# Sliding-window attention pipeline: order of the output-projection (down) matmuls and residual adds at the first step of each KV group, on PE and DVE, with the matching PSUM-reuse wait

A Trainium2 kernel in raw Bass, reviewed for correctness before it was run.

## The reference

~~~python
import math
import jax
import jax.numpy as jnp
from jax import lax
import numpy as np
D_MODEL = 1024
BATCH = 1
SEQ = 1024
DEPTH = 2
N_MIXERS = 3
D_FF = 4 * D_MODEL
NORM_EPS = 1e-6
ROPE_THETA = 10000.0
OUT_SCALE = 0.5
RET_HEADS = 4
RET_DK = D_MODEL // RET_HEADS
RET_DV = 2 * RET_DK
RET_QK = RET_HEADS * RET_DK
RET_V = RET_HEADS * RET_DV
RET_CHUNK = 128
SWA_HEADS = 16
SWA_KV_HEADS = 4
SWA_HEAD_DIM = D_MODEL // SWA_HEADS
SWA_GROUP = SWA_HEADS // SWA_KV_HEADS
SWA_WINDOW = 128
GDN_QK_HEADS = 8
GDN_V_HEADS = 16
GDN_HEAD_DIM = 128
GDN_QK = GDN_QK_HEADS * GDN_HEAD_DIM
GDN_V = GDN_V_HEADS * GDN_HEAD_DIM
GDN_CONV_DIM = 2 * GDN_QK + GDN_V
GDN_CONV = 4
GDN_CHUNK = 64
N_RET = (DEPTH + N_MIXERS - 1) // N_MIXERS
N_SWA = (DEPTH + N_MIXERS - 2) // N_MIXERS
N_GDN = (DEPTH + N_MIXERS - 3) // N_MIXERS
kernel_name = "hybrid_retention_swa_gdn_trunk"
def rmsnorm(x, gain):
    xf = x.astype(jnp.float32)
    y = xf * lax.rsqrt(jnp.mean(xf * xf, axis=-1, keepdims=True) + NORM_EPS)
    return (y * gain.astype(jnp.float32)).astype(x.dtype)
def l2norm(x):
    xf = x.astype(jnp.float32)
    return xf * lax.rsqrt(jnp.sum(xf * xf, axis=-1, keepdims=True) + NORM_EPS)
def rope(x, positions):
    d = x.shape[-1]
    inv_freq = ROPE_THETA ** (-jnp.arange(0, d, 2, dtype=jnp.float32) / d)
    ang = positions.astype(jnp.float32)[:, :, None, None] * inv_freq
    cos, sin = jnp.cos(ang), jnp.sin(ang)
    xf = x.astype(jnp.float32)
    x1, x2 = xf[..., : d // 2], xf[..., d // 2:]
    return jnp.concatenate([x1 * cos - x2 * sin, x2 * cos + x1 * sin], axis=-1).astype(x.dtype)
def retention(h, positions, w_in, w_out):
    b, s, _ = h.shape
    c = RET_CHUNK
    n = s // c
    nh = RET_HEADS
    q, k, v, g = jnp.split(h @ w_in, [RET_QK, 2 * RET_QK, 2 * RET_QK + RET_V], axis=-1)
    q = rope(q.reshape(b, s, nh, RET_DK), positions)
    k = rope(k.reshape(b, s, nh, RET_DK), positions)
    def chunks(t):
        return t.astype(jnp.float32).reshape(b, n, c, nh, -1).transpose(0, 3, 1, 2, 4)
    qc = chunks(q)
    kc = chunks(k) * (RET_DK ** -0.5)
    vc = chunks(v.reshape(b, s, nh, RET_DV))
    log_gamma = jnp.log1p(-(2.0 ** (-5.0 - jnp.arange(nh, dtype=jnp.float32))))
    idx = jnp.arange(c, dtype=jnp.float32)
    diff = idx[:, None] - idx[None, :]
    causal = diff >= 0
    dmat = jnp.where(causal, jnp.exp(log_gamma[:, None, None] * jnp.where(causal, diff, 0.0)), 0.0)
    scores = jnp.einsum("bhncd,bhnsd->bhncs", qc, kc) * dmat[None, :, None]
    o_intra = jnp.einsum("bhncs,bhnse->bhnce", scores, vc)
    q_decay = jnp.exp(log_gamma[:, None] * (idx + 1.0))[None, :, :, None]
    k_decay = jnp.exp(log_gamma[:, None] * (c - 1.0 - idx))[None, :, :, None]
    chunk_decay = jnp.exp(log_gamma * c)[None, :, None, None]
    def step(state, inp):
        q_n, k_n, v_n = inp
        o = jnp.einsum("bhcd,bhde->bhce", q_n * q_decay, state)
        state = state * chunk_decay + jnp.einsum("bhcd,bhce->bhde", k_n * k_decay, v_n)
        return state, o
    state0 = jnp.zeros((b, nh, RET_DK, RET_DV), jnp.float32)
    lead = lambda t: jnp.moveaxis(t, 2, 0)
    _, o_cross = lax.scan(step, state0, (lead(qc), lead(kc), lead(vc)))
    o = o_intra + jnp.moveaxis(o_cross, 0, 2)
    o = o.transpose(0, 2, 3, 1, 4).reshape(b, s, nh, RET_DV)
    mu = jnp.mean(o, axis=-1, keepdims=True)
    var = jnp.mean(jnp.square(o - mu), axis=-1, keepdims=True)
    o = (o - mu) * lax.rsqrt(var + NORM_EPS)
    y = o.reshape(b, s, RET_V) * jax.nn.silu(g.astype(jnp.float32))
    return y.astype(h.dtype) @ w_out
def sliding_window_attention(h, positions, w_in, q_gain, k_gain, sinks, w_out):
    b, s, _ = h.shape
    w = SWA_WINDOW
    n = s // w
    dh = SWA_HEAD_DIM
    q, k, v = jnp.split(h @ w_in, [SWA_HEADS * dh, (SWA_HEADS + SWA_KV_HEADS) * dh], axis=-1)
    q = rope(rmsnorm(q.reshape(b, s, SWA_HEADS, dh), q_gain), positions)
    k = rope(rmsnorm(k.reshape(b, s, SWA_KV_HEADS, dh), k_gain), positions)
    qb = q.reshape(b, n, w, SWA_KV_HEADS, SWA_GROUP, dh)
    def with_prev(t):
        tb = t.reshape(b, n, w, SWA_KV_HEADS, dh)
        prev = jnp.pad(tb[:, :-1], ((0, 0), (1, 0), (0, 0), (0, 0), (0, 0)))
        return jnp.concatenate([prev, tb], axis=2)
    kb = with_prev(k)
    vb = with_prev(v.reshape(b, s, SWA_KV_HEADS, dh))
    scores = jnp.einsum("bnqkgd,bnskd->bnkgqs", qb, kb).astype(jnp.float32) * (dh ** -0.5)
    qpos = w + jnp.arange(w)
    kpos = jnp.arange(2 * w)
    rel = qpos[:, None] - kpos[None, :]
    band = (rel >= 0) & (rel < w)
    has_prev = (jnp.arange(n)[:, None, None] > 0) | (kpos[None, None, :] >= w)
    mask = (band[None] & has_prev)[None, :, None, None]
    scores = jnp.where(mask, scores, -jnp.inf)
    sink = jnp.broadcast_to(
        sinks.astype(jnp.float32).reshape(SWA_KV_HEADS, SWA_GROUP)[None, None, :, :, None, None],
        scores.shape[:-1] + (1,))
    probs = jax.nn.softmax(jnp.concatenate([scores, sink], axis=-1), axis=-1)[..., :-1]
    o = jnp.einsum("bnkgqs,bnskd->bnqkgd", probs.astype(vb.dtype), vb)
    return o.reshape(b, s, SWA_HEADS * dh) @ w_out
def causal_depthwise_conv(x, w):
    ch = x.shape[-1]
    return lax.conv_general_dilated(
        x, w[:, None, :].astype(x.dtype), window_strides=(1,), padding=[(GDN_CONV - 1, 0)],
        dimension_numbers=("NWC", "WIO", "NWC"), feature_group_count=ch)
def chunk_gated_delta_rule(q, k, v, g, beta):
    b, s, nh, dk = q.shape
    dv = v.shape[-1]
    c = GDN_CHUNK
    n = s // c
    def chunks(t):
        return t.astype(jnp.float32).reshape(b, n, c, nh, -1).transpose(0, 3, 1, 2, 4)
    q, k, v = chunks(q), chunks(k), chunks(v)
    g = chunks(g[..., None])[..., 0]
    beta = chunks(beta[..., None])[..., 0]
    g = jnp.cumsum(g, axis=-1)
    tril = jnp.tril(jnp.ones((c, c), dtype=bool))
    strict = jnp.tril(jnp.ones((c, c), dtype=bool), -1)
    decay = jnp.exp(jnp.where(tril, g[..., :, None] - g[..., None, :], -jnp.inf))
    k_beta = k * beta[..., None]
    lower = jnp.where(strict, jnp.einsum("bhncd,bhnsd->bhncs", k_beta, k) * decay, 0.0)
    eye = jnp.eye(c, dtype=jnp.float32)
    t_inv = lax.linalg.triangular_solve(lower + eye, jnp.broadcast_to(eye, lower.shape),
                                        left_side=True, lower=True, unit_diagonal=True)
    u = jnp.einsum("bhncs,bhnse->bhnce", t_inv, v * beta[..., None])
    wk = jnp.einsum("bhncs,bhnsd->bhncd", t_inv, k_beta * jnp.exp(g)[..., None])
    attn = jnp.einsum("bhncd,bhnsd->bhncs", q, k) * decay
    q_in = q * jnp.exp(g)[..., None]
    g_last = g[..., -1]
    k_out = k * jnp.exp(g_last[..., None] - g)[..., None]
    def step(state, inp):
        u_n, w_n, q_n, a_n, k_n, gl_n = inp
        v_new = u_n - jnp.einsum("bhcd,bhde->bhce", w_n, state)
        o = jnp.einsum("bhcd,bhde->bhce", q_n, state) + jnp.einsum("bhcs,bhse->bhce", a_n, v_new)
        state = state * jnp.exp(gl_n)[..., None, None] + jnp.einsum("bhcd,bhce->bhde", k_n, v_new)
        return state, o
    lead = lambda t: jnp.moveaxis(t, 2, 0)
    state0 = jnp.zeros((b, nh, dk, dv), jnp.float32)
    _, o = lax.scan(step, state0, (lead(u), lead(wk), lead(q_in), lead(attn), lead(k_out), lead(g_last)))
    return o.transpose(1, 0, 3, 2, 4).reshape(b, s, nh, dv)
def gated_deltanet(h, w_in, conv_w, a_log, dt_bias, out_gain, w_out):
    b, s, _ = h.shape
    dh = GDN_HEAD_DIM
    qkv, z, beta_logit, a = jnp.split(
        h @ w_in, [GDN_CONV_DIM, GDN_CONV_DIM + GDN_V, GDN_CONV_DIM + GDN_V + GDN_V_HEADS], axis=-1)
    qkv = jax.nn.silu(causal_depthwise_conv(qkv, conv_w))
    q, k, v = jnp.split(qkv, [GDN_QK, 2 * GDN_QK], axis=-1)
    rep = GDN_V_HEADS // GDN_QK_HEADS
    q = jnp.repeat(l2norm(q.reshape(b, s, GDN_QK_HEADS, dh)) * (dh ** -0.5), rep, axis=2)
    k = jnp.repeat(l2norm(k.reshape(b, s, GDN_QK_HEADS, dh)), rep, axis=2)
    v = v.reshape(b, s, GDN_V_HEADS, dh)
    beta = jax.nn.sigmoid(beta_logit.astype(jnp.float32))
    g = -jnp.exp(a_log.astype(jnp.float32)) * jax.nn.softplus(a.astype(jnp.float32) + dt_bias.astype(jnp.float32))
    o = chunk_gated_delta_rule(q, k, v, g, beta)
    o = rmsnorm(o, out_gain) * jax.nn.silu(z.reshape(b, s, GDN_V_HEADS, dh).astype(jnp.float32))
    return o.reshape(b, s, GDN_V).astype(h.dtype) @ w_out
def squared_relu_mlp(h, w_up, w_down):
    return jnp.square(jax.nn.relu(h @ w_up)) @ w_down
def setup_inputs(seed: int = 0) -> dict:
    key = jax.random.key(seed)
    ks = jax.random.split(key, 20)
    def normal(k, shape, scale):
        return jax.random.normal(k, shape, jnp.float32) * scale
    def gain(k, shape):
        return 1.0 + 0.1 * jax.random.normal(k, shape, jnp.float32)
    x = normal(ks[0], (BATCH, SEQ, D_MODEL), 1.0)
    offsets = jax.random.randint(ks[1], (BATCH, 1), 0, SEQ, dtype=jnp.int32)
    positions = (offsets + jnp.arange(SEQ, dtype=jnp.int32)[None, :]).astype(jnp.int32)
    norm_mix = gain(ks[2], (DEPTH, D_MODEL))
    norm_mlp = gain(ks[3], (DEPTH, D_MODEL))
    w_up = normal(ks[4], (DEPTH, D_MODEL, D_FF), D_MODEL ** -0.5)
    w_down = normal(ks[5], (DEPTH, D_FF, D_MODEL), OUT_SCALE * D_FF ** -0.5)
    ret_w_in = normal(ks[6], (N_RET, D_MODEL, 2 * RET_QK + 2 * RET_V), D_MODEL ** -0.5)
    ret_w_out = normal(ks[7], (N_RET, RET_V, D_MODEL), OUT_SCALE * RET_V ** -0.5)
    swa_w_in = normal(ks[8], (N_SWA, D_MODEL, (SWA_HEADS + 2 * SWA_KV_HEADS) * SWA_HEAD_DIM), D_MODEL ** -0.5)
    swa_q_gain = gain(ks[9], (N_SWA, SWA_HEAD_DIM))
    swa_k_gain = gain(ks[10], (N_SWA, SWA_HEAD_DIM))
    swa_sinks = normal(ks[11], (N_SWA, SWA_HEADS), 0.5)
    swa_w_out = normal(ks[12], (N_SWA, SWA_HEADS * SWA_HEAD_DIM, D_MODEL), OUT_SCALE * (SWA_HEADS * SWA_HEAD_DIM) ** -0.5)
    gdn_w_in = normal(ks[13], (N_GDN, D_MODEL, GDN_CONV_DIM + GDN_V + 2 * GDN_V_HEADS), D_MODEL ** -0.5)
    gdn_conv_w = normal(ks[14], (N_GDN, GDN_CONV, GDN_CONV_DIM), GDN_CONV ** -0.5)
    gdn_a_log = jnp.log(jax.random.uniform(ks[15], (N_GDN, GDN_V_HEADS), jnp.float32, minval=1.0, maxval=16.0))
    dt = jnp.exp(jax.random.uniform(ks[16], (N_GDN, GDN_V_HEADS), jnp.float32,
                                    minval=math.log(1e-3), maxval=math.log(1e-1)))
    gdn_dt_bias = dt + jnp.log(-jnp.expm1(-dt))
    gdn_out_gain = gain(ks[17], (N_GDN, GDN_HEAD_DIM))
    gdn_w_out = normal(ks[18], (N_GDN, GDN_V, D_MODEL), OUT_SCALE * GDN_V ** -0.5)
    return {
        "x": x, "positions": positions,
        "norm_mix": norm_mix, "norm_mlp": norm_mlp, "w_up": w_up, "w_down": w_down,
        "ret_w_in": ret_w_in, "ret_w_out": ret_w_out,
        "swa_w_in": swa_w_in, "swa_q_gain": swa_q_gain, "swa_k_gain": swa_k_gain,
        "swa_sinks": swa_sinks, "swa_w_out": swa_w_out,
        "gdn_w_in": gdn_w_in, "gdn_conv_w": gdn_conv_w, "gdn_a_log": gdn_a_log,
        "gdn_dt_bias": gdn_dt_bias, "gdn_out_gain": gdn_out_gain, "gdn_w_out": gdn_w_out,
    }
def reference(x, positions, norm_mix, norm_mlp, w_up, w_down, ret_w_in, ret_w_out,
              swa_w_in, swa_q_gain, swa_k_gain, swa_sinks, swa_w_out,
              gdn_w_in, gdn_conv_w, gdn_a_log, gdn_dt_bias, gdn_out_gain, gdn_w_out):
    for i in range(DEPTH):
        m, j = i % N_MIXERS, i // N_MIXERS
        h = rmsnorm(x, norm_mix[i])
        if m == 0:
            y = retention(h, positions, ret_w_in[j], ret_w_out[j])
        elif m == 1:
            y = sliding_window_attention(h, positions, swa_w_in[j], swa_q_gain[j], swa_k_gain[j],
                                         swa_sinks[j], swa_w_out[j])
        else:
            y = gated_deltanet(h, gdn_w_in[j], gdn_conv_w[j], gdn_a_log[j], gdn_dt_bias[j],
                               gdn_out_gain[j], gdn_w_out[j])
        x = x + y.astype(x.dtype)
        h = rmsnorm(x, norm_mlp[i])
        x = x + squared_relu_mlp(h, w_up[i], w_down[i]).astype(x.dtype)
    return x
_drawn_inputs = setup_inputs
def setup_inputs(seed=0):
    import zlib
    import numpy as np
    out = dict(_drawn_inputs(seed))
    spreads = {}
    factors = {'swa_q_gain': 8.0, 'swa_k_gain': 8.0, 'swa_sinks': 200.0}
    for name, (base, spread) in spreads.items():
        noise = np.random.default_rng([zlib.crc32(name.encode()), seed]).standard_normal(out[name].shape)
        drawn = base * np.exp(spread * noise) if base else spread * noise
        out[name] = jnp.asarray(drawn.astype(out[name].dtype))
    for name, factor in factors.items():
        out[name] = (out[name] * factor).astype(out[name].dtype)
    return out
~~~

## The kernel before

This version passed the check below.

Parts that the change does not touch are left out, as marked.

~~~python
import math
from contextlib import ExitStack
import concourse.bass as bass
from concourse import mybir
F32 = mybir.dt.float32
F32R = mybir.dt.float32r
I32 = mybir.dt.int32
ALU = mybir.AluOpType
ACT = mybir.ActivationFunctionType
AX = mybir.AxisListType
P = 128
D = 1024
S = 1024
KT = D // P
TT = S // P
HALF = 512
EPS = 1e-6
D_FF = 4 * D
PIECE = 1024
RING = 4
HEADS = 4
DK = D // HEADS
DV = 2 * DK
CH = P
NCH = S // CH
SW_HEADS = 16
SW_KV = 4
SW_DH = 64
SW_GQ = (SW_HEADS // SW_KV) * SW_DH
SW_COLS = SW_GQ + 2 * SW_DH
SW_NH = SW_GQ // SW_DH + 1
THETA = 10000.0
RET_GROUPS = HEADS * DV // 256
MLP_GROUPS = D_FF // 256
RET_PIECES = 12
SW_PIECES = 8
PC_OUT = RET_PIECES * HEADS
PC_M0 = PC_OUT + 4 * RET_GROUPS
PC_SW = PC_M0 + 4 * MLP_GROUPS
PC_M1 = PC_SW + SW_PIECES * SW_KV
DG_M0 = RET_GROUPS
DG_SW = DG_M0 + MLP_GROUPS
DG_M1 = DG_SW + SW_KV
RSQ = 9
TWO_PI = 2.0 * math.pi
# ... lines 46 to 48 left out
PI_IN = 3.1415925
NEG = -1e30
NU = TT + 3
ROUND = 12582912.0
def wait(eng, sem, value):
    if isinstance(value, int) and value <= 0:
        return
    eng.wait_ge(sem, value)
def trunk(nc, x_in, positions, norm_mix, norm_mlp, w_up, w_down, ret_in, ret_out, sw_in, q_gain,
          k_gain, sinks, sw_out, c_ident, c_causal, c_mask, c_head, c_freq, c_freq_row, out, y_dram):
    ctx = ExitStack()
    with ctx:
        def sb(name, shape, dt=F32, stack=ctx):
            return stack.enter_context(nc.sbuf_tensor(name, shape, dt))
        def sem(name):
            return ctx.enter_context(nc.semaphore(name))
# ... lines 65 to 169 left out
        ps = ctx.enter_context(nc.psum_tensor("ps", [P, 8, HALF], F32))
        BT = ((6, 7), (6, 7), (6, 7), (2, 3))
        BU = (4, 5)
        BD = (0, 1, 2, 3)
        BV, BG, BK, BSC, BO, BST, BY = 0, 1, 2, 3, 4, 5, 7
        SA, SB, SS, SP_, SO = 0, 1, 2, 4, 6
        BDS = (7, 1)
# ... lines 177 to 228 left out
        down_mm = sem("down_mm")
        x_add = sem("x_add")
        up_mm = sem("up_mm")
        relu_s = sem("relu_s")
# ... lines 233 to 305 left out
        def product(pe, bank, pairs, halfway=None):
            last = None
            for i, (ah, al, bh, bl) in enumerate(pairs):
                if halfway and 2 * i == len(pairs):
                    halfway()
                pe.matmul(bank, ah, bh, start=(i == 0), stop=False)
# ... lines 312 to 366 left out
        def norm_dve(dve, n, u, behind=()):
            lows = norm_lows(dve, n, u - 3) if u >= 3 else []
            if u < TT and u % 2:
                norm_rstd(dve, n, u, lows)
                lows = []
# ... lines 372 to 386 left out
        def norm_pe(pe, n, t):
# ... lines 388 to 390 left out
            else:
                pe.wait_ge(n_scaled, k - TT + 1)
            if n == 3 and t == 0:
                pe.wait_ge(sw_masked, 2 * TT * SW_KV)
            for q in range(2):
# ... lines 396 to 418 left out
        def down_half(pe, g, t, c, b=0, banks=BD):
            nb = len(banks)
            wait(pe, x_add, 16 * g + 2 * t + c + 1 - nb)
            product(pe, ps[:, banks[(2 * t + c) % nb], :],
                    [(aT_hi[b][:, k, t * P:(t + 1) * P], aT_lo[b][:, k, t * P:(t + 1) * P],
# ... lines 424 to 428 left out
        def add_half(dve, g, t, c, banks=BD):
            dve.wait_ge(down_mm, 16 * g + 2 * t + c + 1)
            xs = x[:, t, c * HALF:(c + 1) * HALF]
            dve.tensor_tensor(xs, ps[:, banks[(2 * t + c) % len(banks)], :], xs, ALU.add).then_inc(x_add, 1)
        def add_tile(dve, g, t, banks=BD):
            for c in range(2):
                add_half(dve, g, t, c, banks)
        def last_group_dve(dve, g, n, lo):
            add_tile(dve, g, 0)
            for u in range(NU):
                more = [lambda c=c: add_half(dve, g, u + 1, c) for c in range(2)] if u + 1 < TT else []
                norm_dve(dve, n, u, more)
                lo(u)
        def x_final(eng, g):
            return lambda t: eng.wait_ge(x_add, 16 * g + 2 * t + 2)
        def mlp_up(pe, u, i, halfway=None):
            half, f = i // 2, i % 2
# ... lines 446 to 450 left out
        LAST_TR = {1: {(1, 0): TT - 2, (1, 1): TT - 1}, 3: {(0, 1): TT - 3, (1, 0): TT - 2, (1, 1): TT - 1}}
        def mlp_pe(pe, g, u0, dg0, pc0, n, tile_done):
            pe.wait_ge(w_lo, pc0 + 4 * g + 2)
            for i in range(4):
                if isinstance(g, int) and g == 0:
                    if i == 0:
                        pe.wait_ge(n_sq, TT * (n + 1))
# ... lines 458 to 518 left out
        MLP_LAST = MLP_GROUPS - 1
# ... lines 520 to 533 left out
        def mlp_dve_all(dve, u0, dg0, pc0, last_adds):
            def adds(g):
                for t in range(TT):
                    add_tile(dve, dg0 + g, t)
                    if t == 1:
                        mlp_up_lo(dve, g + 1, pc0)
# ... lines 540 to 553 left out
        def qk_pair(pe, h, i, between=None):
# ... lines 555 to 564 left out
            for a in range(2):
# ... lines 566 to 568 left out
                last = product(pe, ps[:, 2 * (i % 2) + a, :],
                               [(wh[:, k, :], wl[:, k, :], hT_hi[:, k, half * HALF:(half + 1) * HALF],
                                 hT_lo[:, k, half * HALF:(half + 1) * HALF]) for k in range(KT)],
                               between and between[2 * a])
                if a == 1:
                    last.then_inc(qk_mm, 1)
# ... lines 575 to 797 left out
        def head_dve(dve, h, last):
# ... lines 799 to 801 left out
            for i in range(4):
                rope_dve(dve, h, i)
                for j in range(2):
                    m = 4 + 2 * i + j
                    if isinstance(h, int) and h == 0 and m == 4:
                        dve.wait_ge(w_lo, 4)
                    hi, lo, jj = (wv_hi, wv_lo, m - 4) if m < 8 else (wqg_hi, wqg_lo, m - 8)
# ... lines 809 to 826 left out
            dst = y_dram[bass.ds(DV * h, DV), n * P:(n + 1) * P].rearrange("(j p) n -> p j n", p=P)
            sp.dma_start(dst, yT.rearrange("p (j n) -> p j n", n=P)).then_inc(yT_out, 16)
        def head_sp(sp, h, last):
            for j in range(8):
                c = 2 * D + (j // 4) * HEADS * DV
                load_piece(sp, 0, h, RET_PIECES, 4 + j,
                           ret_w[:, 2 * (j % 4):2 * (j % 4) + 2, bass.ds(c + DV * h, DV)], DV)
            for n in range(NCH):
                if n == 4 and not last:
                    qk_sp(sp, h + 1)
                if n == 4 and last:
                    sp.wait_ge(yT_out, 16 * NCH * (HEADS - 1))
                    out_sp(sp, 0)
                if n < NCH - 1:
                    yT_sp(sp, h, n)
        ret_o = ret_out[0].rearrange("(k p) n -> p k n", p=P)
        y_k = y_dram.rearrange("(k p) n -> p k n", p=P)
        def out_sp(sp, g):
            for j in range(2):
                load_piece(sp, PC_OUT, g, 4, j, y_k[:, bass.ds(2 * g + j, 1), :], D)
            for j in range(2):
                load_piece(sp, PC_OUT, g, 4, 2 + j, ret_o[:, bass.ds(2 * g + j, 1), :], D)
        def out_act(act, g, b):
            if isinstance(g, int) and g == 0:
                act.wait_ge(g_mm, NCH * HEADS)
            elif isinstance(g, int) and g == 1:
                act.wait_ge(yt_mm, NCH * HEADS)
            else:
                act.wait_ge(down_mm, 16 * (g - 1))
            for j in range(2):
                split_hi(act, PC_OUT, g, 4, j, aT_hi[b][:, j, :])
            for j in range(2):
                split_hi(act, PC_OUT, g, 4, 2 + j, wd_hi[b][:, j, :])
        def out_lo(dve, g, b, j):
            if j < 2:
                split_lo(dve, PC_OUT, g, 4, j, aT_lo[b][:, j, :], aT_hi[b][:, j, :])
            else:
                split_lo(dve, PC_OUT, g, 4, j, wd_lo[b][:, j - 2, :], wd_hi[b][:, j - 2, :])
        def out_dve(dve, g, b):
            for t in range(TT):
                add_tile(dve, g, t)
                if t % 2 == 0:
                    out_lo(dve, g + 1, 1 - b, t // 2)
        def out_pe(pe, g, b, tile_done=None):
            pe.wait_ge(w_lo, PC_OUT + 4 * g + 4)
            for t in range(TT):
                down_tile(pe, g, t, b)
                if tile_done:
                    tile_done(t)
        sw_w = sw_in[0].rearrange("(k p) n -> p k n", p=P)
        sw_o = sw_out[0].rearrange("(k p) n -> p k n", p=P)
        KC = SW_HEADS * SW_DH
        VC = KC + SW_KV * SW_DH
        def sw_sp_in(sp, g):
            for j in range(2):
                load_piece(sp, PC_SW, g, SW_PIECES, j, sw_w[:, :, bass.ds(SW_GQ * g + j * P, P)], P)
            for j in range(2):
                m = PC_SW + SW_PIECES * g + 2 + j
                wait(sp, w_lo, m - RING + 1)
                apart(sp)
                c = KC if j == 0 else VC
                dst = raw[:, 2 + j, 0:KT * SW_DH].rearrange("p (k n) -> p k n", n=SW_DH)
                sp.dma_start(dst, sw_w[:, :, bass.ds(c + SW_DH * g, SW_DH)]).then_inc(raw_in[2 + j], 16)
        def sw_sp_out(sp, g):
            for j in range(4):
                m = PC_SW + SW_PIECES * g + 4 + j
                wait(sp, w_lo, m - RING + 1)
                apart(sp)
                src = sw_o[:, bass.ds(2 * g + j // 2, 1), (j % 2) * HALF:(j % 2 + 1) * HALF]
                dst = raw[:, j, 0:HALF].rearrange("p (k n) -> p k n", n=HALF)
                sp.dma_start(dst, src).then_inc(raw_in[j], 16)
        def sw_piece(j):
            if j < 2:
                return (raw[:, j, :].rearrange("p (k n) -> p k n", n=P),
                        ws_hi[:, :, j * P:(j + 1) * P], ws_lo[:, :, j * P:(j + 1) * P])
            if j < 4:
                c = SW_GQ + (j - 2) * SW_DH
                return (raw[:, j, 0:KT * SW_DH].rearrange("p (k n) -> p k n", n=SW_DH),
                        ws_hi[:, :, c:c + SW_DH], ws_lo[:, :, c:c + SW_DH])
            k, c = (j - 4) // 2, (j % 2) * HALF
            return raw[:, j - 4, 0:HALF], wd_hi[0][:, k, c:c + HALF], wd_lo[0][:, k, c:c + HALF]
        def sw_split_hi(act, g, j):
            arrived(act, PC_SW, g, SW_PIECES, j)
            src, hi, _ = sw_piece(j)
            act.activation(hi, src, ACT.Copy).then_inc(w_hi, 1)
        def sw_split_lo(dve, g, j):
            dve.wait_ge(w_hi, PC_SW + SW_PIECES * g + j + 1)
            src, hi, lo = sw_piece(j)
            dve.tensor_tensor(lo, src, hi.bitcast(F32), ALU.subtract).then_inc(w_lo, 1)
        def a_pe(pe, g, t):
            i = TT * g + t
            if t == 0:
                pe.wait_ge(w_lo, PC_SW + SW_PIECES * g + 4)
                if isinstance(g, int) and g == 0:
                    pe.wait_ge(x_add, 16 * DG_SW)
            if isinstance(g, int) and g == 0:
                hT_ready(pe, 2, min(t, TT - 1))
            wait(pe, sw_vlo, i)
            product(pe, ps[:, SA, 0:SW_COLS],
                    [(hT_hi[:, k, t * P:(t + 1) * P], hT_lo[:, k, t * P:(t + 1) * P], ws_hi[:, k, :], ws_lo[:, k, :])
                     for k in range(KT)]).then_inc(a_mm, 1)
        def b_pe(pe, g, t):
            i = TT * g + t
            pe.wait_ge(sw_radd, i + 1)
            wait(pe, sw_qlo, 2 * i)
            wait(pe, x_add, 16 * DG_SW + 2 * (i - 2))
            krf = kr[:, :, :].rearrange("p a d -> p (a d)")
            for j in range(2):
                pe.transpose(ps[:, SB, j * P:(j + 1) * P], qr[:, j * P:(j + 1) * P], ident[:])
            pe.transpose(ps[:, SB, 2 * P:3 * P], krf[:, SW_DH:3 * SW_DH], ident[:])
            pe.transpose(ps[:, SB, 3 * P:4 * P], krf[:, 0:2 * SW_DH], ident[:]).then_inc(b_mm, 1)
        def c_pe(pe, g, t):
            i = TT * g + t
            pe.wait_ge(sw_qlo, 2 * (i + 1))
            for j in range(2):
                wait(pe, sw_masked, 2 * (i - 1) + j + 1)
                product(pe, ps[:, SS + j, :],
                        [(qT_hi[:, j, :], qT_lo[:, j, :], kT_hi[:].rearrange("p e s n -> p (e s n)"),
                          kT_lo[:].rearrange("p e s n -> p (e s n)"))]).then_inc(c_mm, 1)
        def d_pe(pe, g, t):
            i = TT * g + t
            pe.wait_ge(sw_prob, 2 * (i + 1))
            for s in range(2):
                wait(pe, sw_plo, 2 * (i - 1) + s + 1)
                for hh in range(4):
                    last = pe.transpose(ps[:, SP_ + s, hh * P:(hh + 1) * P], prob[:, hh, s, :], ident[:])
                last.then_inc(d_mm, 1)
        def e_pe(pe, g, t):
            i = TT * g + t
            pe.wait_ge(sw_plo, 2 * (i + 1))
            wait(pe, sw_olo, i)
            if isinstance(g, int) and i == 0:
                hT_ready(pe, 2, TT - 1)
            pairs = []
            for s in range(2):
                vs = t % 4 if t % 2 == s else (t - 1) % 4
                for odd in range(2):
                    c = slice(2 * SW_DH * vs + SW_DH * (1 - odd), 2 * SW_DH * vs + SW_DH * (3 - odd))
                    pairs.append((vp_hi[:, c], vp_lo[:, c], pT_hi[:, s, odd::2, :], pT_lo[:, s, odd::2, :]))
            product(pe, ps[:, SO, 0:2 * P].rearrange("p (j n) -> p j n", n=P), pairs).then_inc(e_mm, 1)
        def f_pe(pe, g, t, c):
            i = TT * g + t
            if c == 0:
                pe.wait_ge(sw_olo, i + 1)
                if t == 0:
                    pe.wait_ge(w_lo, PC_SW + SW_PIECES * g + 8)
            down_half(pe, DG_SW + g, t, c, 0, BDS)
        def v_cols(t):
            c = SW_DH * (2 * (t % 4) + 1)
            return slice(c, c + SW_DH)
        def sq_act(act, g, t):
            i = TT * g + t
            act.wait_ge(a_mm, i + 1)
            wait(act, sw_rcos, i)
            wait(act, sw_rsin, i)
            act.activation(qkn, ps[:, SA, 0:SW_NH * SW_DH].rearrange("p (a d) -> p a d", d=SW_DH),
                           ACT.Square).then_inc(sw_sq, 1)
        def copy_act(act, g, t):
            i = TT * g + t
            wait(act, sw_norm, i)
            act.activation(qk_raw[:], ps[:, SA, 0:SW_NH * SW_DH].rearrange("p (a d) -> p a d", d=SW_DH),
                           ACT.Copy).then_inc(sw_raw, 1)
            wait(act, e_mm, i - 2)
            act.activation(vp_hi[:, v_cols(t)], ps[:, SA, SW_GQ + SW_DH:SW_COLS],
                           ACT.Copy).then_inc(sw_vhi, 1)
        def prob_act(act, g, t):
            i = TT * g + t
            act.wait_ge(sw_den, 2 * (i + 1))
            for hh in (2, 3):
                last = act.activation(prob[:, hh, :, :], prob[:, hh, :, :], ACT.Copy, scale=rden[:, hh:hh + 1])
            last.then_inc(sw_prob, 1)
        def qkT_act(act, g, t):
            i = TT * g + t
            act.wait_ge(b_mm, i + 1)
            wait(act, c_mm, 2 * i)
            tr = ps[:, SB, :].rearrange("p (j n) -> p j n", n=P)
            act.activation(qT_hi[:], tr[:, 0:2, :], ACT.Copy).then_inc(sw_qhi, 1)
            act.activation(kT_hi[:, :, t % 2, :], tr[:, 2:4, :], ACT.Copy).then_inc(sw_qhi, 1)
        def pT_act(act, g, t):
            i = TT * g + t
            for s in range(2):
                act.wait_ge(d_mm, 2 * i + s + 1)
                wait(act, e_mm, i)
                act.activation(pT_hi[:, s, :, :], ps[:, SP_ + s, :].rearrange("p (j n) -> p j n", n=P),
                               ACT.Copy).then_inc(sw_phi, 1)
        def exp_act(act, g, t):
            i = TT * g + t
            act.wait_ge(sw_max, 5 * (i + 1))
            wait(act, sw_den, 2 * i)
            for hh in range(4):
                act.activation(prob[:, hh, :, :], prob[:, hh, :, :], ACT.Exp, bias=nmax[:, hh:hh + 1],
                               accum_out=ssum[:, hh:hh + 1]).then_inc(sw_exp, 1)
            act.activation(esink[:], sdif[:], ACT.Exp).then_inc(sw_exp, 1)
        def oT_act(act, g, t):
            i = TT * g + t
            act.wait_ge(e_mm, i + 1)
            wait(act, down_mm, 16 * (DG_SW + g - 1) + 2 * t + 2)
            act.activation(aT_hi[0][:, :, t * P:(t + 1) * P], ps[:, SO, 0:2 * P].rearrange("p (j n) -> p j n", n=P),
                           ACT.Copy).then_inc(sw_ohi, 1)
        def qkT_dve(dve, g, t):
            i = TT * g + t
            tr = ps[:, SB, :].rearrange("p (j n) -> p j n", n=P)
            dve.wait_ge(sw_qhi, 2 * i + 2)
            dve.tensor_tensor(qT_lo[:], tr[:, 0:2, :], qT_hi[:].bitcast(F32), ALU.subtract).then_inc(sw_qlo, 1)
            dve.tensor_tensor(kT_lo[:, :, t % 2, :], tr[:, 2:4, :], kT_hi[:, :, t % 2, :].bitcast(F32),
                              ALU.subtract).then_inc(sw_qlo, 1)
        def pT_dve(dve, g, t, s):
            i = TT * g + t
            dve.wait_ge(sw_phi, 2 * i + s + 1)
            dve.tensor_tensor(pT_lo[:, s, :, :], ps[:, SP_ + s, :].rearrange("p (j n) -> p j n", n=P),
                              pT_hi[:, s, :, :].bitcast(F32), ALU.subtract).then_inc(sw_plo, 1)
# ... lines 1038 to 1098 left out
            q4 = qr.rearrange("p (a e d) -> p a e d", e=2, d=h)
            k3 = kr[:, 1, :].rearrange("p (e d) -> p e d", e=2)
            pool.tensor_tensor(q4, x4[:, 0:nq], coss[:, t, :].unsqueeze(1).unsqueeze(1).to_broadcast([P, nq, 2, h]),
                               ALU.mult)
            pool.tensor_tensor(k3, x4[:, nq], coss[:, t, :].unsqueeze(1).to_broadcast([P, 2, h]),
                               ALU.mult).then_inc(sw_rcos, 1)
            pool.wait_ge(sw_rcos, i + 1)
            pool.wait_ge(sw_rsin, i + 1)
            s4 = rope_s.rearrange("p a (e d) -> p a e d", e=2)
            pool.tensor_tensor(q4[:, :, 0, :], q4[:, :, 0, :], s4[:, 0:nq, 1, :], ALU.subtract)
            pool.tensor_tensor(q4[:, :, 1, :], q4[:, :, 1, :], s4[:, 0:nq, 0, :], ALU.add)
            pool.tensor_tensor(k3[:, 0, :], k3[:, 0, :], s4[:, nq, 1, :], ALU.subtract)
            pool.tensor_tensor(k3[:, 1, :], k3[:, 1, :], s4[:, nq, 0, :], ALU.add).then_inc(sw_radd, 1)
        def prob_dve(dve, g, t):
            i = TT * g + t
            dve.wait_ge(sw_den, 2 * (i + 1))
            half = prob[:, 0:2, :, :].rearrange("p h s n -> p h (s n)")
            dve.tensor_tensor(half, half, rden[:, 0:2].unsqueeze(2).to_broadcast([P, 2, 2 * P]),
                               ALU.mult).then_inc(sw_prob, 1)
        def oT_dve(dve, g, t):
            i = TT * g + t
            dve.wait_ge(sw_ohi, i + 1)
            dve.tensor_tensor(aT_lo[0][:, :, t * P:(t + 1) * P], ps[:, SO, 0:2 * P].rearrange("p (j n) -> p j n", n=P),
                              aT_hi[0][:, :, t * P:(t + 1) * P].bitcast(F32), ALU.subtract).then_inc(sw_olo, 1)
        def drain_pe(pe, s, at):
            if (s, at) == (TT, "end"):
                norm_pe(pe, 3, 0)
            if (s, at) == (TT + 1, "D"):
                norm_pe(pe, 3, 1)
            if (s, at) == (TT + 1, "end"):
                norm_pe(pe, 3, 2)
            if (s, at) == (TT + 2, "end"):
                norm_pe(pe, 3, 3)
                norm_pe(pe, 3, 4)
        def drain_act(act, s, at):
            ready = x_final(act, DG_M1 - 1)
            if (s, at) == (TT - 1, "pT"):
                act.wait_ge(a_mm, TT * SW_KV)
                for t in range(4):
                    norm_sq(act, 3, t, ready)
            if (s, at) == (TT, "pT"):
                norm_scale(act, 3, 0)
                norm_scale(act, 3, 1)
            if (s, at) == (TT, "oT"):
                norm_hi(act, 3, 0)
            if (s, at) == (TT + 1, "pT"):
                norm_hi(act, 3, 1)
                norm_scale(act, 3, 2)
                norm_sq(act, 3, 4, ready)
            if (s, at) == (TT + 1, "oT"):
                norm_hi(act, 3, 2)
                norm_scale(act, 3, 3)
                norm_sq(act, 3, 5, ready)
                act.wait_ge(e_mm, TT * SW_KV)
                mlp_up_hi(act, 0, PC_M1, (0,))
                norm_hi(act, 3, 3)
                mlp_up_hi(act, 0, PC_M1, (1,))
                norm_scale(act, 3, 4)
                norm_sq(act, 3, 6, ready)
                norm_sq(act, 3, 7, ready)
                norm_hi(act, 3, 4)
                norm_scale(act, 3, 5)
                norm_scale(act, 3, 6)
                norm_hi(act, 3, 5)
                norm_scale(act, 3, 7)
                norm_hi(act, 3, 6)
                norm_hi(act, 3, 7)
        def drain_dve(dve, s, at):
            def lows(*tiles):
                for t in tiles:
                    for low in norm_lows(dve, 3, t):
                        low()
            if (s, at) == (TT - 1, "end"):
                norm_rstd(dve, 3, 1)
            if (s, at) == (TT, "pT"):
                norm_rstd(dve, 3, 3)
            if (s, at) == (TT, "end"):
                lows(0)
            if (s, at) == (TT + 1, "down"):
                lows(1)
            if (s, at) == (TT + 1, "end"):
                lows(2)
                norm_rstd(dve, 3, 5)
                mlp_up_lo(dve, 0, PC_M1, (0,))
                lows(3)
                mlp_up_lo(dve, 0, PC_M1, (1,))
            if (s, at) == (TT + 2, "end"):
                norm_rstd(dve, 3, 7)
                lows(4, 5, 6, 7)
        def sw_steps(which, eng):
            def item(g, s, lag):
                if s - lag >= 0:
                    return (g, s - lag)
                if isinstance(g, int) and g == 0:
                    return None
                return (g - 1, s - lag + TT)
            def run(f, g, s, lag):
                it = item(g, s, lag)
                if it and (s - lag < TT):
                    f(eng, *it)
            def step(g, s, last_group):
                if which == "pe":
                    if isinstance(g, int) and g == 0 and s == 1:
                        norm_pe(eng, 2, TT - 2)
                        norm_pe(eng, 2, TT - 1)
                    run(a_pe, g, s, 0)
                    run(b_pe, g, s, 1)
                    run(d_pe, g, s, 2)
                    if last_group:
                        drain_pe(eng, s, "D")
                    run(lambda *a: f_pe(*a, 0), g, s, 3)
                    run(c_pe, g, s, 1)
                    run(lambda *a: f_pe(*a, 1), g, s, 3)
                    run(e_pe, g, s, 2)
                    if last_group:
                        drain_pe(eng, s, "end")
                if which == "act":
                    run(sq_act, g, s, 0)
                    run(qkT_act, g, s, 1)
                    run(copy_act, g, s, 0)
                    run(pT_act, g, s, 2)
                    if s == 2:
                        eng.wait_ge(down_mm, 16 * (DG_SW + g))
                        for j in range(4, 8):
                            sw_split_hi(eng, g, j)
                    if s == TT - 1 and not last_group:
                        eng.wait_ge(a_mm, TT * (g + 1))
                        for j in range(4):
                            sw_split_hi(eng, g + 1, j)
                    if last_group:
                        drain_act(eng, s, "pT")
                    run(exp_act, g, s, 1)
                    run(oT_act, g, s, 2)
                    if last_group:
                        drain_act(eng, s, "oT")
                    run(prob_act, g, s, 1)
                if which == "dve":
                    run(qkT_dve, g, s, 1)
                    run(var_dve, g, s, 0)
                    behind = item(g, s, 2)
                    lows = [lambda j=j: pT_dve(eng, *behind, j) for j in range(2)] if behind and s - 2 < TT else []
                    softmax = item(g, s, 1)
                    masks = ([lambda j=j: mask_half(eng, *softmax, j) for j in range(2)] +
                             [lambda j=j: max_dve(eng, *softmax, j) for j in range(2)] +
                             [lambda j=j: sink_dve(eng, *softmax, j) for j in range(2)]
                             if softmax and s - 1 < TT else [])
                    if s == TT - 1 and not last_group:
                        splits = [lambda j=j: sw_split_lo(eng, g + 1, j) for j in range(4)]
                        work = lows + splits[:1] + masks[:4] + splits[1:3] + masks[4:] + splits[3:]
                    else:
                        work = lows + masks
                        if last_group and s == TT:
                            work = lows + [lambda: drain_dve(eng, s, "pT")] + masks
                    if s < TT:
                        scale_dve(eng, g, s, work)
                    else:
                        for w in work:
                            w()
                    if s == 2:
                        for j in range(4, 8):
                            sw_split_lo(eng, g, j)
                    down = item(g, s, 3)
                    if down and s - 3 < TT:
                        add_tile(eng, DG_SW + down[0], down[1], BDS)
                    if last_group:
                        drain_dve(eng, s, "down")
                    run(oT_dve, g, s, 2)
                    run(den_dve, g, s, 1)
                    run(prob_dve, g, s, 1)
                    if last_group:
                        drain_dve(eng, s, "end")
                if which == "pool":
                    run(rope_sw_pool, g, s, 0)
                    if last_group and s == TT - 1:
                        for t in range(TT):
                            norm_pool(eng, 3, t, x_final(eng, DG_M1 - 1))
            def group(g, last_group):
                for s in range(TT):
                    step(g, s, last_group)
            group(0, False)
            with eng.Fori(1, SW_KV - 1) as g:
                group(g, False)
            group(SW_KV - 1, True)
            for s in range(TT, TT + 3):
                step(SW_KV - 1, s, True)
        SW_FIRST_SPLITS = {2: (0, 1), 4: (2, 3)}
        SW_TABLES = {4: (0, 3), 6: (3, 8), 7: (8, 11), 8: (11, 17)}
        def table(dve, base, angle, turn, work, quarter):
            steps = (
                lambda: dve.tensor_scalar(work, angle, 1.0 / TWO_PI, quarter, ALU.mult, ALU.add),
                lambda: dve.tensor_scalar(work, work, ROUND, ROUND, ALU.add, ALU.subtract),
                lambda: dve.scalar_tensor_tensor(turn, work, -C1, angle, ALU.mult, ALU.add),
                lambda: dve.scalar_tensor_tensor(turn, work, -C2, turn, ALU.mult, ALU.add),
                lambda: dve.scalar_tensor_tensor(turn, work, -C3, turn, ALU.mult, ALU.add),
                lambda: dve.tensor_scalar(turn, turn, quarter * TWO_PI, PI_IN, ALU.add, ALU.min),
                lambda: dve.tensor_scalar(turn, turn, -PI_IN, None, ALU.max),
            )
            def one(n, step):
                dve.wait_ge(tab, base + n)
                step().then_inc(tab, 1)
            return [lambda n=n, step=step: one(n, step) for n, step in enumerate(steps)]
        @block.sync
        def _(sp):
            load_x(sp, 0)
            load_x(sp, 1)
            load_gain(sp, 0, norm_mix[0])
            sp.dma_start(pos_i, positions[0].partition_broadcast(P)).then_inc(pos_in, 16)
            for dst, src in ((ident[:], c_ident), (causal[:], c_causal), (headc[:], c_head), (freq[:], c_freq)):
                sp.dma_start(dst, src).then_inc(const_in, 16)
            load_x(sp, 2)
            load_x(sp, 3)
            qk_sp(sp, 0, (0, 1))
            for t in range(4, TT):
                load_x(sp, t)
            qk_sp(sp, 0, (2, 3))
            load_gain(sp, 1, norm_mlp[0])
            head_sp(sp, 0, False)
            with sp.Fori(1, HEADS - 1) as h:
                yT_sp(sp, h - 1, NCH - 1)
                head_sp(sp, h, False)
            yT_sp(sp, HEADS - 2, NCH - 1)
            head_sp(sp, HEADS - 1, True)
            sp.wait_ge(v_mm, NCH * HEADS)
            for t in range(TT):
                load_x(sp, t)
            out_sp(sp, 1)
            yT_sp(sp, HEADS - 1, NCH - 1)
            with sp.Fori(2, RET_GROUPS - 2) as g:
                out_sp(sp, g)
            sp.wait_ge(yT_out, 16 * NCH * HEADS)
            for g in (RET_GROUPS - 2, RET_GROUPS - 1):
                out_sp(sp, g)
            mlp_sp_all(sp, 0, PC_M0)
            load_gain(sp, 2, norm_mix[1])
            sw_sp_in(sp, 0)
            sp.wait_ge(a_lo_s, 4 * MLP_GROUPS)
            for a in range(SW_NH - 1):
                sp.dma_start(qkgain[:, a, :], q_gain[0].partition_broadcast(P)).then_inc(sw_const, 16)
            sp.dma_start(qkgain[:, SW_NH - 1, :], k_gain[0].partition_broadcast(P)).then_inc(sw_const, 16)
            sp.dma_start(sink_b[:], sinks[0].partition_broadcast(P)).then_inc(sw_const, 16)
            sp.dma_start(pos_si[:], positions[0].rearrange("(t p) -> p t", p=P),
                         allow_slow_non_contiguous=True).then_inc(sw_const, 16)
            sp.dma_start(freq_row[:], c_freq_row).then_inc(sw_const, 16)
            sp.dma_start(swmask[:], c_mask).then_inc(sw_const, 16)
            with sp.Fori(0, SW_KV - 1) as g:
                sw_sp_out(sp, g)
                sw_sp_in(sp, g + 1)
            sw_sp_out(sp, SW_KV - 1)
            load_gain(sp, 3, norm_mlp[1])
            mlp_sp_all(sp, 1, PC_M1)
            for t in range(TT):
                sp.wait_ge(x_add, 16 * (DG_M1 + MLP_LAST) + 2 * t + 2)
                sp.dma_start(out[0, t * P:(t + 1) * P, :], x[:, t, :]).then_inc(stored, 16)
            sp.wait_ge(stored, 16 * TT)
        @block.scalar
        def _(act):
            ready = lambda t: act.wait_ge(x_in_s[t], 16)
            weights = lambda j: split_hi(act, 0, 0, RET_PIECES, j, wqg_hi[:, j, :])
            norm_sq(act, 0, 0, ready)
            norm_sq(act, 0, 1, ready)
            norm_sq(act, 0, 2, ready)
            norm_scale(act, 0, 0)
            norm_sq(act, 0, 3, ready)
            norm_hi(act, 0, 0)
            weights(0)
            norm_scale(act, 0, 2)
            norm_hi(act, 0, 1)
            weights(1)
# ... lines 1367 to 1397 left out
            for u in range(NU):
                norm_act(act, 2, u, x_final(act, DG_SW - 1))
                if u == 2:
                    act.wait_ge(a_lo_s, 4 * MLP_GROUPS)
# ... lines 1402 to 1412 left out
        def _(dve):
# ... lines 1414 to 1442 left out
            for t in range(TT):
                dve.wait_ge(x_in_s[t], 32)
                add_tile(dve, 0, t)
                if 3 <= t < 7:
                    out_lo(dve, 1, 1, t - 3)
# ... lines 1448 to 1461 left out
            def attention_ahead(u):
                for j in SW_FIRST_SPLITS.get(u, ()):
                    sw_split_lo(dve, 0, j)
                for step in table_steps[slice(*SW_TABLES.get(u, (0, 0)))]:
                    step()
            mlp_dve_all(dve, 0, DG_M0, PC_M0, lambda: last_group_dve(dve, DG_SW - 1, 2, attention_ahead))
            dve.wait_ge(tab_act, 4)
            dve.wait_ge(sw_zero, 5)
            sw_steps("dve", dve)
            mlp_dve_all(dve, MLP_GROUPS, DG_M1, PC_M1,
                        lambda: [add_tile(dve, DG_M1 + MLP_LAST, t) for t in range(TT)])
        @block.gpsimd
        def _(pool):
# ... lines 1475 to 1494 left out
            for t in range(TT):
                norm_pool(pool, 2, t, x_final(pool, DG_SW - 1))
            sw_steps("pool", pool)
            mlp_pool_all(pool, MLP_GROUPS)
# ... lines 1499 to 1513 left out
_INS = ["x", "positions", "norm_mix", "norm_mlp", "w_up", "w_down", "ret_w_in", "ret_w_out", "swa_w_in",
# ... lines 1515 to 1533 left out
def kernel(**inputs):
# ... lines 1535 to 1542 left out
    for name, a in arrays.items():
        args.append(nc.dram_tensor(name, a.shape, mybir.dt.from_np(a.dtype), kind="ExternalInput").ap())
    out = nc.dram_tensor("out", (1, S, D), F32, kind="ExternalOutput").ap()
    y_dram = nc.dram_tensor("y_dram", (HEADS * DV, S), F32, kind="Internal").ap()
# ... lines 1547 to 1550 left out
~~~

## The change

The attention steps are software-pipelined across KV groups, so the first step of a group still carries the lagging down projection of the previous group's tile 5. The change issues that down projection at the very start of step 0 on PE, and its residual add at the start of step 0 on DVE, so that the down projection runs before the new group's first projection. Because the second down half shares PSUM bank 1 with the q/k transposes, the bank-reuse wait in `b_pe` is raised by one tile for the transpose that now follows the earlier down projection.

~~~diff
--- before.py
+++ after.py
@@ -928,9 +928,9 @@
         def b_pe(pe, g, t):
             i = TT * g + t
             pe.wait_ge(sw_radd, i + 1)
             wait(pe, sw_qlo, 2 * i)
-            wait(pe, x_add, 16 * DG_SW + 2 * (i - 2))
+            wait(pe, x_add, 16 * DG_SW + 2 * (i - 1 if t == TT - 1 else i - 2))
             krf = kr[:, :, :].rearrange("p a d -> p (a d)")
             for j in range(2):
                 pe.transpose(ps[:, SB, j * P:(j + 1) * P], qr[:, j * P:(j + 1) * P], ident[:])
             pe.transpose(ps[:, SB, 2 * P:3 * P], krf[:, SW_DH:3 * SW_DH], ident[:])
@@ -1200,16 +1200,21 @@
                 if which == "pe":
                     if isinstance(g, int) and g == 0 and s == 1:
                         norm_pe(eng, 2, TT - 2)
                         norm_pe(eng, 2, TT - 1)
+                    if s == 0:
+                        run(lambda *a: f_pe(*a, 0), g, s, 3)
+                        run(lambda *a: f_pe(*a, 1), g, s, 3)
                     run(a_pe, g, s, 0)
                     run(b_pe, g, s, 1)
                     run(d_pe, g, s, 2)
                     if last_group:
                         drain_pe(eng, s, "D")
-                    run(lambda *a: f_pe(*a, 0), g, s, 3)
+                    if s:
+                        run(lambda *a: f_pe(*a, 0), g, s, 3)
                     run(c_pe, g, s, 1)
-                    run(lambda *a: f_pe(*a, 1), g, s, 3)
+                    if s:
+                        run(lambda *a: f_pe(*a, 1), g, s, 3)
                     run(e_pe, g, s, 2)
                     if last_group:
                         drain_pe(eng, s, "end")
                 if which == "act":
@@ -1232,8 +1237,11 @@
                     if last_group:
                         drain_act(eng, s, "oT")
                     run(prob_act, g, s, 1)
                 if which == "dve":
+                    down = item(g, s, 3)
+                    if s == 0 and down:
+                        add_tile(eng, DG_SW + down[0], down[1], BDS)
                     run(qkT_dve, g, s, 1)
                     run(var_dve, g, s, 0)
                     behind = item(g, s, 2)
                     lows = [lambda j=j: pT_dve(eng, *behind, j) for j in range(2)] if behind and s - 2 < TT else []
@@ -1256,10 +1264,9 @@
                             w()
                     if s == 2:
                         for j in range(4, 8):
                             sw_split_lo(eng, g, j)
-                    down = item(g, s, 3)
-                    if down and s - 3 < TT:
+                    if s and down and s - 3 < TT:
                         add_tile(eng, DG_SW + down[0], down[1], BDS)
                     if last_group:
                         drain_dve(eng, s, "down")
                     run(oT_dve, g, s, 2)
~~~

## The check

The check is the build for the chip, then a run in the instruction-level simulator with its race detector on. The run must end, and the outputs must be finite and agree with the reference within bounds. The ways it can end:

A. it passes
B. a data race: two accesses to the same memory (SBUF, PSUM or DRAM) that nothing orders, a PSUM bank conflict among them
C. a semaphore race: a wait that different increments can meet, or an increment or clear that is not ordered with a wait and can change what the wait sees
D. deadlock or hang: instructions wait on each other for ever, whether the build finds the cycle, the simulator stops, or the run times out
E. NaN or inf turns up in an output or on the way
F. wrong values: finite, but they differ from the reference by more than the check allows
G. a read of memory that was never written or still holds another tile's data, or an access out of bounds
H. the build refuses the kernel: no space, an operand or instruction that the hardware rules do not allow, or a check of the builder such as low-precision accumulation
I. the chip stops the program with an error

## The review, before the run

**Bank 1, the shared resource.** `SB` is 1 and `BDS = (7, 1)`, so the `c=1` down half writes the bank that `b_pe` transposes into. Two orders are needed.
- `f_pe(.., 1)` must follow the qkT reads of the last transpose.
- `b_pe` must follow the add that drains the last down half.

**Step 0 of groups 1 to 3, PE.**
- `item(g, 0, 3)` gives `(g-1, 5)`, so both halves of tile 5 are now issued first.
- The previous transpose into bank 1 is `b_pe(g-1, 6)` at step 7. `c_pe(g-1, 6)` in that step waits `sw_qlo` at `2 * (i + 1)`, so both qkT reads are finished. Safe.
- `f_pe` waits `sw_olo` at `i + 1` for tile 5. `oT_dve` supplies it in DVE step 7, which needs nothing from PE step 0. Safe.
- Bank 7 and the alternation of halves are still guarded by the `x_add` wait in `down_half`. Safe.
- `b_pe(g-1, 7)` comes next. With i = 8(g-1)+7 it waits for `16 * DG_SW + 2 * (i - 1)`, which is the count after tile 5's add. That is the right new value here.

**Step 0, DVE.** `add_tile` for tile 5 runs first and waits `down_mm`. PE issues those matmuls before anything that needs DVE step 0. `qkT_dve` for tile 7 then follows `b_pe` and ACT. There is no cycle. For g = 0, `item` returns None, so neither engine runs the early part.

**Other buffers.** `aT_hi[0]`, `aT_lo[0]` and `wd_*` keep their guards: `oT_act` waits `down_mm`, and the step 2 splits wait `16 * (DG_SW + g)`. Shapes, dtypes and arithmetic do not change.

**The drain, least trusted.** The last group's tile 7 has no following step 0. `for s in range(TT, TT + 3): step(SW_KV - 1, s, True)` runs `b_pe(3, 7)` at s = 8. There `if s == 0` is false and `if s:` is true, so the down projection keeps its old place. PE order at s = 8 is `b_pe(3,7)`, `d_pe(3,6)`, drain "D", `f_pe(3,5,0)`, `c_pe(3,7)`, `f_pe(3,5,1)`, `e_pe(3,6)`.

The new wait in `b_pe` tests only `t == TT - 1`, so it also applies to this trip:
- i = 8*3 + 7 = 31, so the wait is for `x_add >= 16*DG_SW + 60`.
- The last down projection before it is tile 4 at s = 7. Its add leaves `x_add` at `16*DG_SW + 2*(24+5)`, which is `16*DG_SW + 58`.
- The two missing increments are the adds of tile 5. `add_half` makes them only after `dve.wait_ge(down_mm, 16 * g + 2 * t + c + 1)`.
- That `down_mm` comes from `f_pe(3, 5, 0)` and `f_pe(3, 5, 1)`, which stand behind `b_pe(3, 7)` in PE's own stream.

The matmul queue does not reorder around a blocked wait in program order, and `add_half` is the only incrementer of `x_add` shown. PE therefore waits for an add that waits for PE. DVE also stalls: at s = 8 `qkT_dve(3,7)` waits `sw_qhi`, which ACT raises only after `b_mm` from the blocked transposes. The old value, `2*(i-2)` = 58, was met here.

Groups 0 to 2 are unaffected, because their tile 7 runs in the next group's step 0 after the moved down projection. The run should proceed through most of the attention and stop in the last group's drain. No earlier race or value error was found on the way, and the expressions build for both integer and loop-register g.

A: 2%, B: 2%, C: 1%, D: 93%, E: 0%, F: 1%, G: 0%, H: 1%, I: 0%

Forecast: D

## The result

The version deadlocked.

~~~text
DeadlockException: Deadlock detected!
simulate(): machine quiescent with 26 timeline(s) still parked — deadlock:
  core 0 I-13901: parked on DeviceAcquire { device: Engine { engine: PE, component: WAIT_STAGE }, role: OTHER, parts: DeviceParts { mask: 65535, mode: 0 } }
  core 0 I-13901: parked on SemWait { wait: SyncWait { sync_type: semaphore, id: 164, ant_name: Some("x_add"), wait_mode: sem_ge_imm, wait_value: Some(444), wait_reg: None }, receive_overhead_ns: 29 }
  core 0 I-13902: parked on DeviceAcquire { device: Engine { engine: PE, component: WAIT_STAGE }, role: OTHER, parts: DeviceParts { mask: 65535, mode: 0 } }
  core 0 I-13903: parked on DeviceAcquire { device: Engine { engine: PE, component: WAIT_STAGE }, role: OTHER, parts: DeviceParts { mask: 65535, mode: 0 } }
  core 0 I-13904: parked on DeviceAcquire { device: Engine { engine: PE, component: WAIT_STAGE }, role: OTHER, parts: DeviceParts { mask: 65535, mode: 0 } }
  core 0 I-13906: parked on DeviceAcquire { device: Engine { engine: PE, component: WAIT_STAGE }, role: OTHER, parts: DeviceParts { mask: 65535, mode: 0 } }
  core 0 I-2802: parked on SemWait { wait: SyncWait { sync_type: semaphore, id: 184, ant_name: Some("b_mm"), wait_mode: sem_ge_imm, wait_value: Some(32), wait_reg: None }, receive_overhead_ns: 4 }
  core 0 I-728: parked on SemWait { wait: SyncWait { sync_type: semaphore, id: 118, ant_name: Some("w_lo"), wait_mode: sem_ge_reg, wait_value: None, wait_reg: Some("SP_tmp_725") }, receive_overhead_ns: 0 }
  core 0 I-7600: parked on SemWait { wait: SyncWait { sync_type: semaphore, id: 185, ant_name: Some("sw_qhi"), wait_mode: sem_ge_imm, wait_value: Some(64), wait_reg: None }, receive_overhead_ns: 7 }
  core 0 I-7601: parked on DeviceAcquire { device: Engine { engine: DVE, component: WAIT_STAGE }, role: OTHER, parts: DeviceParts { mask: 65535, mode: 0 } }
  core 0 I-7603: parked on DeviceAcquire { device: Engine { engine: DVE, component: WAIT_STAGE }, role: OTHER, parts: DeviceParts { mask: 65535, mode: 0 } }
  core 0 I-7605: parked on DeviceAcquire { device: Engine { engine: DVE, component: WAIT_STAGE }, role: OTHER, parts: DeviceParts { mask: 65535, mode: 0 } }
  core 0 I-7607: parked on DeviceAcquire { device: Engine { engine: DVE, component: WAIT_STAGE }, role: OTHER, parts: DeviceParts { mask: 65535, mode: 0 } }
  core 0 I-7609: parked on DeviceAcquire { device: Engine { engine: DVE, component: WAIT_STAGE }, role: OTHER, parts: DeviceParts { mask: 65535, mode: 0 } }
[cut]
~~~

## The repair

A later version passed the same check. Against the failing version:

~~~diff
--- before.py
+++ after.py
@@ -1195,30 +1195,30 @@
             def run(f, g, s, lag):
                 it = item(g, s, lag)
                 if it and (s - lag < TT):
                     f(eng, *it)
             def step(g, s, last_group):
                 if which == "pe":
                     if isinstance(g, int) and g == 0 and s == 1:
                         norm_pe(eng, 2, TT - 2)
                         norm_pe(eng, 2, TT - 1)
-                    if s == 0:
+                    if s % TT == 0:
                         run(lambda *a: f_pe(*a, 0), g, s, 3)
                         run(lambda *a: f_pe(*a, 1), g, s, 3)
                     run(a_pe, g, s, 0)
                     run(b_pe, g, s, 1)
                     run(d_pe, g, s, 2)
                     if last_group:
                         drain_pe(eng, s, "D")
-                    if s:
+                    if s % TT:
                         run(lambda *a: f_pe(*a, 0), g, s, 3)
                     run(c_pe, g, s, 1)
-                    if s:
+                    if s % TT:
                         run(lambda *a: f_pe(*a, 1), g, s, 3)
                     run(e_pe, g, s, 2)
                     if last_group:
                         drain_pe(eng, s, "end")
                 if which == "act":
                     run(sq_act, g, s, 0)
                     run(qkT_act, g, s, 1)
                     run(copy_act, g, s, 0)
                     run(pT_act, g, s, 2)
@@ -1233,19 +1233,19 @@
                     if last_group:
                         drain_act(eng, s, "pT")
                     run(exp_act, g, s, 1)
                     run(oT_act, g, s, 2)
                     if last_group:
                         drain_act(eng, s, "oT")
                     run(prob_act, g, s, 1)
                 if which == "dve":
                     down = item(g, s, 3)
-                    if s == 0 and down:
+                    if s % TT == 0 and down:
                         add_tile(eng, DG_SW + down[0], down[1], BDS)
                     run(qkT_dve, g, s, 1)
                     run(var_dve, g, s, 0)
                     behind = item(g, s, 2)
                     lows = [lambda j=j: pT_dve(eng, *behind, j) for j in range(2)] if behind and s - 2 < TT else []
                     softmax = item(g, s, 1)
                     masks = ([lambda j=j: mask_half(eng, *softmax, j) for j in range(2)] +
                              [lambda j=j: max_dve(eng, *softmax, j) for j in range(2)] +
                              [lambda j=j: sink_dve(eng, *softmax, j) for j in range(2)]
@@ -1259,19 +1259,19 @@
                             work = lows + [lambda: drain_dve(eng, s, "pT")] + masks
                     if s < TT:
                         scale_dve(eng, g, s, work)
                     else:
                         for w in work:
                             w()
                     if s == 2:
                         for j in range(4, 8):
                             sw_split_lo(eng, g, j)
-                    if s and down and s - 3 < TT:
+                    if s % TT and down and s - 3 < TT:
                         add_tile(eng, DG_SW + down[0], down[1], BDS)
                     if last_group:
                         drain_dve(eng, s, "down")
                     run(oT_dve, g, s, 2)
                     run(den_dve, g, s, 1)
                     run(prob_dve, g, s, 1)
                     if last_group:
                         drain_dve(eng, s, "end")
                 if which == "pool":
~~~

## Which parts matter

Each of these was run through the same check:

- the repair without its part at lines 1212 to 1215 (from `if s:`) of the failing version: failed with a data race ("PsumBankConflict: PSUM bank conflict (core 0): DVE READ(ps) and the earlier PE WRITE(ps) both use PSUM bank 7, partitions 0-31, and nothing orders them: the earlier instruction is PE instruction #9129 and engine DVE is only synchronized with PE instructions through #9120. Two engines may not access one 2048-byte PSUM bank within the same 32-partition quadrant at the same time, reads included and whether or not their bytes overlap (here partitions 0-127 on PE and 0-127 on DVE): the bank is one single-ported RAM per partition and the hardware does not arbi")
- the repair without its part at lines 1268 to 1268 (from `if s and down and s - 3 < TT:`) of the failing version: failed with a data race ("RaceCondition: Single-core race (core 0) / READ(x) without proper synchronization with prior op WRITE(x) which is DVE instruction #2590, but this READ is only synchronized with DVE instructions through #2585. / Prior Instruction I-7713 : DVE TensorTensor wait:S[down_mm]>=447 out=[dt.float32@x_set+7168:[[8192, 128], [1, 512]]] in=[dt.float32@ps_set+3584:[[4096, 128], [1, 512]], dt.float32@x_set+7168:[[8192, 128], [1, 512]]] op=AluOpType.add  update:S[x_add]++1")
- only the part of the repair at lines 1204 to 1204 (from `if s == 0:`) of the failing version: deadlocked, as before
- only the part of the repair at lines 1212 to 1215 (from `if s:`) of the failing version: deadlocked, as before
- only the part of the repair at lines 1242 to 1242 (from `if s == 0 and down:`) of the failing version: deadlocked, as before
- only the part of the repair at lines 1268 to 1268 (from `if s and down and s - 3 < TT:`) of the failing version: deadlocked, as before

## Why

The fault is that the new wait in `b_pe` goes by the tile, while the reordering that makes the wait reachable goes by the step number. The wait is

`wait(pe, x_add, 16 * DG_SW + 2 * (i - 1 if t == TT - 1 else i - 2))`

and the early issue stands under `if s == 0:` on PE and `if s == 0 and down:` on DVE. Tile 7 of groups 0 to 2 reaches `b_pe` in step 0 of the next group. Tile 7 of the last group reaches it at s = 8, in `for s in range(TT, TT + 3)`, where neither test holds.

`DG_SW` is 8 + 16 = 24, so 16 * DG_SW is 384. On that trip i = 8 * 3 + 7 = 31 and the wait is 384 + 60 = 444, the value printed for I-13901. After tile 4's adds at s = 7, `x_add` is 442. The missing two are tile 5's adds.

PE order at s = 8 in the failing version is `b_pe(3,7)`, `d_pe(3,6)`, `f_pe(3,5,0)`, `c_pe(3,7)`, `f_pe(3,5,1)`, `e_pe(3,6)`. The waiter stands before the matmuls whose adds it waits for.

DVE closes a second loop. Its order is `qkT_dve(3,7)`, then later `add_tile` for tile 5. `qkT_dve` waits for `sw_qhi` at 2 * 31 + 2 = 64 (I-7600). ACT raises that only after `b_mm` reaches 32 (I-2802), and `b_mm` comes from the transposes that PE has not issued.

The repair changes `s == 0` to `s % TT == 0` and `s` to `s % TT`, so that s = 8 follows the order of step 0. Its four parts do two jobs.

- Lines 1204 and 1242 break the cycle. Either alone still deadlocks: with only 1204 the add stays behind `qkT_dve`, and with only 1242 the add waits for a `down_mm` that PE has not raised.
- Lines 1212 to 1215 and 1268 take away the old issue at s = 8, so that tile 5 is not done twice. Each alone also deadlocks.

Without 1212 to 1215, PE projects tile 5 again and raises `down_mm` to 446. Tile 6's first add, which waits for 445, is then released before `f_pe(3,6,0)` and can read bank 7 against it. The message reports a conflict between a DVE read and a PE write on bank 7. Its gap from #9120 to #9129 fits one `norm_pe` of eight instructions after `d_pe(3,7)`, but that body is partly left out.

Without 1268, DVE adds tile 5 twice, so `x_add` reaches 448 after tile 6. The reader of tile 7 waits for 432 + 14 + 2 = 448 and passes before tile 7's add. The message names the write with `wait:S[down_mm]>=447`, which is 16 * 27 + 2 * 7 + 0 + 1: tile 7, first half. The engine of the read is not named.

This is a cure: the wait stays at its raised value and its producers now come first. Not run: the repair without 1204, without 1242, or without both 1212 to 1215 and 1268. Also not run: keeping the old order in the drain and using `i - 2` there, which the old order met with 442.

## On a chip

It would hang on a chip too, since by the code PE waits for an `x_add` that only DVE raises, and DVE's adds stand behind a wait that needs PE. The Trainium skill, "Debugging Trainium Hangs", lists an unsatisfiable set of semaphore waits as a cause of kernel hangs and gives the timeout such a run ends in; no chip run is shown.

## The review in hindsight

The review was right, in letter and in place. The step that decided it was to ask where tile 7 of the last group runs, once groups 0 to 2 had come out clean: "The new wait in `b_pe` tests only `t == TT - 1`, so it also applies to this trip". It then put numbers on it, a wait for `16*DG_SW + 60` against a count of `16*DG_SW + 58`, and those are 444 and 442. It listed PE's order at s = 8 before saying who waits for whom.

It also found the second hold, that `qkT_dve(3,7)` waits for `sw_qhi` behind the blocked transposes. It mentions this only as a consequence ("DVE also stalls"). The runs of parts, read with the code, show that it is a cycle of its own: with the PE early issue alone extended to s = 8, the kernel still deadlocks, and by the code DVE's add still comes after `qkT_dve`. That is a matter of emphasis, not an error in the forecast.

## What to carry to other kernels

When work is moved earlier in one step of a software pipeline and a wait is raised to match, list every trip that executes the wait and every trip that executes the move. The drain after the last group is one place to look: here the wait tested the tile, the move tested the step number, and only s = 8 separated them.
When a move spans two engines, check each trip on both of them: the work must be issued once, at the new place or the old one, with every wait between the two still reachable; here both engines had to agree on which. The runs show a deadlock when only one side's early issue is extended, and a data race when one engine issues the work twice; by the code the extra increments release later waits early.
